# A change to a kernel

A Trainium2 kernel in raw Bass. Each change is traced through the code before it is run; then its result is given, and at the end why.

## The inputs

From the reference program:

~~~python
D_MODEL = 1024
BATCH = 1
SEQ = 512
DEPTH = 1
GRID_W = 64
CTX_LEN = 256
RET_HEADS = 4
RET_DK = 128
RET_DV = 128
RET_CHUNK = 128
GLA_HEADS = 4
GLA_DK = 64
GLA_DV = 128
GLA_RANK = 16
GLA_TAU = 16.0
GLA_CHUNK = 64
RET_WIDTH = RET_HEADS * RET_DV
GLA_WIDTH = GLA_HEADS * GLA_DV
D_MIX = RET_WIDTH + GLA_WIDTH
D_FF = 2816
N_MOD = 9
ROPE_BASE = 10000.0
EPS = 1e-6
IN_WIDTHS = (RET_HEADS * RET_DK, RET_HEADS * RET_DK, RET_WIDTH, RET_WIDTH,
             GLA_HEADS * GLA_DK, GLA_HEADS * GLA_DK, GLA_WIDTH, GLA_WIDTH, GLA_RANK, GLA_RANK)
IN_COLS = sum(IN_WIDTHS)
IN_SPLITS = tuple(int(v) for v in np.cumsum(IN_WIDTHS)[:-1])
DEPTH_2 = 2
N_MIXERS = 4
F32 = jnp.float32
ML_HEADS = 4
ML_DK = 256
ML_DV = 512
ML_QK = ML_HEADS * ML_DK
ML_INNER = ML_HEADS * ML_DV
ML_CHUNK = 64
ML_SPLITS = (ML_QK, 2 * ML_QK, 2 * ML_QK + ML_INNER, 2 * ML_QK + 2 * ML_INNER, 2 * ML_QK + 3 * ML_INNER)
ML_PROJ = 2 * ML_QK + 3 * ML_INNER + 4 * ML_HEADS
AT_HEADS = 16
def setup_inputs(seed=0):
    out = dict(first_inputs(seed))
    for name, value in second_inputs(seed + 1).items():
        if name != "x":
            out[name + "_2"] = value
    return out
def setup_inputs(seed=0):
    import zlib
    import numpy as np
    out = dict(_drawn_inputs(seed))
    spreads = {}
    factors = {'norm1_w': 6.663,
     'norm2_w': 2.946,
     'ret_norm_w': 7.98,
     'gla_gate_w_f': 2.861,
     'gla_gate_w_b': 2.686,
     'gla_norm_w': 8.0,
     'norm3_w': 7.101,
     'ada_b_2': 3.734,
     'norm_g_2': 8.0,
     'ml_head_g_2': 8.0,
     'at_q_g_2': 8.0,
     'at_k_g_2': 8.0,
     'at_sink_2': 8.0}
    for name, (base, spread) in spreads.items():
        noise = np.random.default_rng([zlib.crc32(name.encode()), seed]).standard_normal(out[name].shape)
        drawn = base * np.exp(spread * noise) if base else spread * noise
        out[name] = jnp.asarray(drawn.astype(out[name].dtype))
    for name, factor in factors.items():
        out[name] = (out[name] * factor).astype(out[name].dtype)
    return out
~~~

## The kernel

This version passes the check below. Parts that the changes do not touch are left out, as marked.

~~~python
import numpy as np
D = 1024
T = 768
C = 256
L = 512
EPS = 1e-6
NEG = -3.0e38
FFN_GROUPS = [(0, 3), (3, 3), (6, 3), (9, 2)]
G1 = 3 * 1024
RQ, RK, RV, RG, GQ, GK, GV, GG, GR = 0, 512, 1024, 1536, 2048, 2304, 2560, 3072, 3584
MQ, MK, MV, MO, MZ, MG = 0, 1024, 2048, 4096, 6144, 8192
AQ, AK, AV, AZ = 0, 1024, 1280, 1536
# ... lines 13 to 83 left out
    at, o = {}, 0
    for n, w in sizes:
        at[n] = (o, w)
# ... lines 87 to 166 left out
    def up(self, *key):
        self.first.n += self.step
        self.value[key] = self.first.n
        return self.sem, self.step
    def also(self, *key):
        self.value[key] = self.first.n
    def at(self, *key):
        return (self.sem, self.value[key]) if self.first.counted else (self.sem, 0)
    def last(self):
        return self.sem, self.first.n
# ... lines 177 to 183 left out
def build(nc, wts, vec, con, conds, xin, cin, cin2, out):
# ... lines 185 to 189 left out
    MUL, ADD, SUB, MAX, MIN = ALU.mult, ALU.add, ALU.subtract, ALU.max, ALU.min
# ... lines 191 to 197 left out
    def at(name, shape, dt, off):
        return nc.alloc_sbuf_tensor_at(name, shape, dt, offset=base + off)
# ... lines 200 to 241 left out
    ones, ident, blk64, perm = (con0[:, 128 * i:128 * i + 128] for i in range(4))
    def V(n, i=0, w=1):
        return vecs[:, VEC[n][0] + i:VEC[n][0] + i + w]
    bank = [stack.enter_context(nc.psum_tensor(f"ps{i}", [128, 512], F32)) for i in range(8)]
# ... lines 246 to 261 left out
    W_OF = {chunks[n][0:2] + (chunks[n][3],): m for m, n in enumerate(big)}
# ... lines 263 to 294 left out
    emptied = [None] * 8
    def empty(pe, *banks):
        for b in banks:
            if emptied[b]:
                s, key = emptied[b]
                pe.wait_ge(*s.at(*key))
                emptied[b] = None
    def by_features(pe, m, b, sh, sl, lat, ctx, ready=None, mid=None):
        nk, h, l = parts(m)
        pe.wait_ge(*w_low.at(m))
        empty(pe, *([b[0], b[1]] if lat else []), *([b[2]] if ctx else []))
        if ready:
            for k in range(nk):
                ready(0, k)
                for f in range(2):
                    for a, (w, s) in enumerate(((h, sh), (l, sh), (h, sl))):
                        i = pe.matmul(bank[b[f]][:, :], w[:, k, 128 * f:128 * f + 128], s[:, k, LAT], start=k == 0 and a == 0,
                                      stop=k == nk - 1 and a == 2, skip_group_check=True)
            i.then_inc(*gemm.up(m, 0))
            gemm.also(m, 1)
            gemm.also(m)
            if mid:
                mid()
            if ctx:
                for f in range(2):
                    for k in range(nk):
                        ready(1, k)
                        for a, (w, s) in enumerate(((h, sh), (l, sh), (h, sl))):
                            i = pe.matmul(bank[b[2]][:, 256 * f:256 * f + 256], w[:, k, 128 * f:128 * f + 128], s[:, k, CTX],
                                          start=k == 0 and a == 0, stop=k == nk - 1 and a == 2, skip_group_check=True)
                i.then_inc(*gemm.up(m))
            return
        for f in range(2):
            cols = slice(128 * f, 128 * f + 128)
            for k in range(nk):
                for a, (w, s) in enumerate(((h, sh), (h, sl), (l, sh))):
                    st, en = k == 0 and a == 0, k == nk - 1 and a == 2
                    if ctx:
                        i = pe.matmul(bank[b[2]][:, 256 * f:256 * f + 256], w[:, k, cols], s[:, k, CTX], start=st, stop=en,
                                      skip_group_check=True)
                    if lat:
                        i = pe.matmul(bank[b[f]][:, :], w[:, k, cols], s[:, k, LAT], start=st, stop=en, skip_group_check=True)
            i.then_inc(*gemm.up(m, f))
            if f == 0 and mid:
                mid()
        gemm.also(m)
# ... lines 341 to 353 left out
    def idle_products(pe, b, n):
        empty(pe, b)
        for _ in range(n):
            pe.matmul(bank[b][:, :], ones, con0[:, :], start=True, stop=True, skip_group_check=True)
    squared = signal("squared")
    sums_added = signal("sums_added")
    sums_out = signal("sums_out")
    root = signal("root")
    rstd = signal("rstd")
# ... lines 363 to 380 left out
    def square_tile(act, z, k, tokens):
# ... lines 382 to 385 left out
        act.activation((z.sq[k % 2] if k else z.acc)[:, r], x[:, k, r], ACT.Square).then_inc(*squared.up(z.n, k))
# ... lines 387 to 393 left out
    def column_sums(pe, n, acc, lo, b, ready, idle=0):
        s, key = ready
        if idle:
            idle_products(pe, b, idle)
        pe.wait_ge(*s.at(*key))
# ... lines 399 to 401 left out
        i.then_inc(*sums_out.up(n))
        emptied[b] = rstd, (n, 0)
    def rstd_columns(dve, n, b, t0, t1, count, slot):
        c = cb[:, slot, t0:t1]
        dve.wait_ge(*sums_out.at(n))
        dve.tensor_scalar(c, bank[b][:, t0:t1], 1.0 / count, EPS, MUL, ADD).then_inc(*rstd.up(n, 0))
        dve.wait_ge(*root.at(n))
        dve.reciprocal(c, c).then_inc(*rstd.up(n))
    def root_columns(act, n, t0, t1, slot):
        c = cb[:, slot, t0:t1]
        act.wait_ge(*rstd.at(n, 0))
        act.activation(c, c, ACT.Sqrt).then_inc(*root.up(n))
    def diagonals(dve, dg, slot, t0, t1):
        n = t1 - t0
        shp = [128, n, 128]
        return dve.tensor_tensor(dg[:, 128 * t0:128 * t1].rearrange("p (t n) -> p t n", t=n), ident.unsqueeze(1).broadcast_to(shp),
                                 cb[:, slot, t0:t1].unsqueeze(2).broadcast_to(shp), MUL)
    def norm_diagonals(dve, n, dg, lo, slot):
        dve.wait_ge(*rstd.last())
# ... lines 421 to 423 left out
    def norm_spread(pe, n, dg, lo, before=0, after=0):
# ... lines 425 to 428 left out
        pe.matmul(bank[6][:, :], ones, dg[:, LAT], start=True, stop=True, skip_group_check=True).then_inc(*spread.up(n, 0))
        emptied[6] = scaled, (n, 0, 7)
        if lo == 0:
            empty(pe, 7)
            pe.wait_ge(*diag.at(n, 1))
            pe.matmul(bank[7][:, CTX], ones, dg[:, CTX], start=True, stop=True, skip_group_check=True).then_inc(*spread.up(n, 1))
# ... lines 435 to 468 left out
    def gain(dve, i, wname, w0, M, part, ctx=True):
# ... lines 470 to 508 left out
    def start_act(act):
# ... lines 510 to 513 left out
        act.activation(cs1[:, :, :], V("c1", 0, 16).rearrange("p (k s) -> p k s", s=2), ACT.Silu).then_inc(*cond.up(1))
# ... lines 515 to 583 left out
    def load_direct(sp, d):
        if d < len(small):
            if d >= 3:
                u = Side(1, d - 3) if d - 3 < 56 else Side(2, d - 59)
                sp.wait_ge(*mod.at(*u.key))
# ... lines 589 to 642 left out
    def ffn_pe(pe, n, norm):
# ... lines 644 to 648 left out
        for p0, np_ in FFN_GROUPS:
            for p in range(p0, p0 + np_):
                ready = (lambda c, k: pe.wait_ge(*h_low.at(norm, c, k))) if p == 0 else None
# ... lines 652 to 661 left out
            def ready(c, k):
                if c == 0:
                    p = p0 + k // 2
                    if p == p0 + np_ - 1:
                        pe.wait_ge(*u_low.at(n, p, k % 2))
                    else:
                        pe.wait_ge(*u_low_pool.at(n, p, k % 2))
# ... lines 669 to 689 left out
    def ffn_act(act, n, norm):
# ... lines 691 to 702 left out
        for p0, np_ in FFN_GROUPS:
            for p in range(p0, p0 + np_):
# ... lines 705 to 728 left out
                for f in range(2):
                    k = 2 * (p - p0) + f
                    if k == 0 and p0:
                        act.wait_ge(*gemm.at(W_OF[f"ffn{n}_w2", 2 * prev, 768]))
# ... lines 733 to 814 left out
    def add_to_x(dve, w, b, m, gate, ctx, *key):
        for f in range(2):
            k = 2 * m + f
            dve.wait_ge(*gemm.at(w, f))
            dve.scalar_tensor_tensor(x[:, k, LAT], bank[b[f]][:, :], gate(k, 0), x[:, k, LAT], MUL, ADD).then_inc(*resid.up(*key, m, f))
            resid.also(key[0], "lat", k)
            resid.also(key[0], "x", k)
        if ctx:
            dve.wait_ge(*gemm.at(w))
            for f in range(2):
                k = 2 * m + f
                dve.scalar_tensor_tensor(x[:, k, CTX], bank[b[2]][:, 256 * f:256 * f + 256], gate(k, 1), x[:, k, CTX], MUL,
                                         ADD).then_inc(*resid.up(*key, m, 2))
# ... lines 828 to 861 left out
    def tail_pe(pe, name, k0, sh, sl, z, ready, beside):
# ... lines 863 to 875 left out
        pe.wait_ge(*w_low.at(tail_w(name, k0, 0)))
# ... lines 877 to 883 left out
        for i in range(2):
            for ft in range(0 if i else 3, 8):
                beside(i, ft)
                if i == 0 and ft == 4:
                    pe.wait_ge(*w_low.at(tail_w(name, k0, ft)))
# ... lines 889 to 900 left out
    def tail_square(act, name, z, i, ft):
# ... lines 902 to 905 left out
        act.activation((z.sq[ft % 2] if ft else z.acc)[:, p.cols], x[:, ft, p.cols], ACT.Square).then_inc(*squared.up(z.n, i, ft))
    def tail_sums(pool, z, i, after=None):
# ... lines 908 to 915 left out
    def part_sums_pe(pe, z, i):
# ... lines 917 to 921 left out
        j.then_inc(*sums_out.up(z.n, p.c))
        emptied[p.b] = rstd, (z.n, p.c, 0)
    def part_root_act(act, z, i):
        p = z.parts[i]
        c = cb[:, z.slot, p.t0:p.t1]
        act.wait_ge(*rstd.at(z.n, p.c, 0))
        act.activation(c, c, ACT.Sqrt).then_inc(*root.up(z.n, p.c))
    def part_factors_dve(dve, z, i):
        p = z.parts[i]
        c = cb[:, z.slot, p.t0:p.t1]
        dve.wait_ge(*sums_out.at(z.n, p.c))
        dve.tensor_scalar(c, bank[p.b][:, p.t0:p.t1], 1.0 / D, EPS, MUL, ADD).then_inc(*rstd.up(z.n, p.c, 0))
        dve.wait_ge(*root.at(z.n, p.c))
        dve.reciprocal(c, c).then_inc(*rstd.up(z.n, p.c))
        dve.wait_ge(*rstd.last())
        diagonals(dve, z.dg, z.slot, p.t0, p.t1).then_inc(*diag.up(z.n, p.c))
    def part_spread_pe(pe, z, i):
# ... lines 939 to 941 left out
        pe.matmul(bank[p.b][:, 0:p.n], ones, z.dg[:, p.cols], start=True, stop=True, skip_group_check=True).then_inc(*spread.up(z.n, p.c))
        emptied[p.b] = scaled, (z.n, p.c, 7)
# ... lines 944 to 963 left out
    def tail_act(act, name, k0, z, q, at, after=None):
# ... lines 965 to 1053 left out
    y_low = signal("y_low")
    y_low_pool = signal("y_low_pool")
# ... lines 1056 to 1064 left out
        emptied[b] = rope_raw, (nr,)
# ... lines 1066 to 1086 left out
    def values_act(act, w, b, dst, c1, *key):
        act.wait_ge(*gemm.at(w))
        for i in range(3):
            act.activation(dst[:, 2 * i:2 * i + 2, c1:c1 + 256], bank[b[i]][:, :].rearrange("p (t n) -> p t n", t=2),
                           ACT.Copy).then_inc(*values_out.up(*key, i))
# ... lines 1092 to 1109 left out
    def wide_values_act(act, w, dst, *key):
        for t in range(6):
            act.wait_ge(*gemm.at(w, t))
            act.activation(dst[:, t, :], bank[t][:, :], ACT.Copy).then_inc(*values_out.up(*key, t))
        high_part(act, w + 2)
    def gates_pe(pe, w, b, key, mid=None):
        by_features(pe, w, b, hh, hl, True, False, mid=mid)
        for f in range(2):
            emptied[b[f]] = gate_out, key + (f,)
    def gates_act(act, w, b, dst, j, key):
        for f in range(2):
            act.wait_ge(*gemm.at(w, f))
            act.activation(dst[:, 2 * j + f, :], bank[b[f]][:, :], ACT.Silu).then_inc(*gate_out.up(*key, f))
# ... lines 1123 to 1159 left out
        emptied[bb] = weighed, (h, jt)
# ... lines 1161 to 1182 left out
        emptied[ob] = head_out, (h,)
    def from_context_act(act, h):
        act.wait_ge(*head.at(h))
        if h >= 2:
            act.wait_ge(*y_low_pool.at("r", h - 2))
        act.activation(oo[h % 2][:, :], bank[2 + 3 * (h % 2)][:, :], ACT.Copy).then_inc(*head_out.up(h))
    MEAN = (0, 1, 3, 4)
    def centred_pe(pe, h):
        empty(pe, MEAN[h])
        pe.wait_ge(*head_out.at(h))
        pe.matmul(bank[MEAN[h]][:, :], ones, oo[h % 2][:, :], start=True, stop=True, skip_group_check=True).then_inc(*mean.up(h))
        emptied[MEAN[h]] = centred, (h,)
# ... lines 1195 to 1198 left out
    def centred_act(act, h):
        i = h % 2
        act.wait_ge(*centred.at(h))
        act.activation(vv[i][:, :], oo[i][:, :], ACT.Square).then_inc(*head_sq.up(h))
    def normed_head_pe(pe, h):
        empty(pe, MEAN[h])
        pe.wait_ge(*head_sq.at(h))
        pe.matmul(bank[MEAN[h]][:, :], ones, vv[h % 2][:, :], start=True, stop=True, skip_group_check=True).then_inc(*head_var.up(h))
        emptied[MEAN[h]] = head_eps, (h,)
    def normed_head_dve(dve, h):
        i = h % 2
        dve.wait_ge(*head_var.at(h))
        dve.tensor_scalar(vv[i][:, :], bank[MEAN[h]][:, :], 1.0 / 128, EPS, MUL, ADD).then_inc(*head_eps.up(h))
        dve.wait_ge(*gate_out.at("r", h // 2, h % 2))
        dve.scalar_tensor_tensor(oo[i][:, :], oo[i][:, :], V("ret_norm_w", h), rg[:, h, :], MUL, MUL).then_inc(*vstep.up())
        dve.wait_ge(*head_root.at(h))
        dve.reciprocal(vv[i][:, :], vv[i][:, :]).then_inc(*vstep.up())
        dve.wait_ge(*vstep.last())
        dve.tensor_tensor(oo[i][:, :], oo[i][:, :], vv[i][:, :], MUL).then_inc(*head_done.up(h))
    def normed_head_act(act, h):
        i = h % 2
        act.wait_ge(*head_eps.at(h))
        act.activation(vv[i][:, :], vv[i][:, :], ACT.Sqrt).then_inc(*head_root.up(h))
        act.wait_ge(*head_done.at(h))
        act.activation(yhs[:, h, :], oo[i][:, :], ACT.Copy).then_inc(*y_high.up("r", h))
    def normed_head_pool(pool, h):
        pool.wait_ge(*y_high.at("r", h))
        pool.tensor_tensor(yls[:, h, :], oo[h % 2][:, :], yhs[:, h, :].bitcast(F32), SUB).then_inc(*y_low_pool.up("r", h))
# ... lines 1227 to 1229 left out
    def key_rows_pe(pe, j, J):
# ... lines 1231 to 1235 left out
        for k in range(8):
            if j == 0 and J == 0:
                pe.wait_ge(*h_low.at(2, 1, k))
            for a, (u, s) in enumerate(((h, hh), (h, hl), (l, hh))):
# ... lines 1240 to 1244 left out
    def retention_pe(pe):
# ... lines 1246 to 1251 left out
        for j in range(2):
            by_features(pe, w_in(RK + 256 * j), SETS[j], hh, hl, True, False, (lambda c, k: pe.wait_ge(*h_low.at(2, 0, k))) if j == 0 else None)
        for f in range(2):
            rope_pe(pe, f, SETS[0][f])
        by_features(pe, w_in(RQ), SETS[0], hh, hl, True, False)
        for f in range(2):
            rope_pe(pe, 2 + f, SETS[1][f])
        by_features(pe, w_in(RQ + 256), SETS[1], hh, hl, True, False)
# ... lines 1260 to 1279 left out
        for jt in range(4):
            if jt == 2:
                idle_products(pe, 2, 2)
# ... lines 1283 to 1337 left out
    def retention_dve(dve):
        d8 = V("decay", 0, 8)
# ... lines 1340 to 1367 left out
        for jt in range(4):
# ... lines 1369 to 1396 left out
    gg = G_("g", [128, 4, L], 0)
# ... lines 1398 to 1418 left out
    gy, gyl = G_("y", [128, 4, L], 24576, F32R), G_("yl", [128, 4, L], 36864, F32R)
    gdg = G_("dg", [128, 4 * L], 8192)
    gsq = G_("sq", [128, 4, L], 73728)
    SIDES = ((0, C, 6), (C, T, 7))
    class Lat:
        def __init__(self, t):
            self.t = t
        def __getitem__(self, i):
            p, k, s = i
            return self.t[p, k, s.start - C:s.stop - C]
# ... lines 1429 to 1444 left out
    far_out = signal("far_out")
# ... lines 1446 to 1450 left out
    query_exp = signal("query_exp")
    query_decayed = signal("query_decayed")
    gla_state = signal("gla_state")
    gla_state_out = signal("gla_state_out")
    gla_head = signal("gla_head")
    gla_sq = signal("gla_sq")
    gla_scaled = signal("gla_scaled")
# ... lines 1458 to 1469 stand in the diff
                between(m)
    def outproj_act(act, name, k0, between, norm=None, tokens=None):
        for m in range(4):
            if norm:
                for k in (2 * m, 2 * m + 1):
                    square_tile(act, norm, k, tokens)
            high_part(act, W_OF[name, k0, 256 * m] + 2)
            between(m)
    def outproj_dve(dve, name, k0, gate, ctx, key, between, norm=None):
        for m in range(4):
            w = W_OF[name, k0, 256 * m]
            add_to_x(dve, w, SETS[m % 2], m, gate, ctx, key, 0)
# ... lines 1482 to 1485 left out
            between(m)
    def outproj_sp(sp, name, k0):
        for m in range(4):
            load_weights(sp, W_OF[name, k0, 256 * m] + 4)
# ... lines 1490 to 1492 left out
    def tiles_of(t):
        return t.rearrange("p (j n) -> p j n", j=4)
# ... lines 1495 to 1509 left out
    def spans_dve(dve, s):
# ... lines 1511 to 1517 left out
        shp = [128, 2, (T - lo) // (2 * m), m]
# ... lines 1519 to 1523 left out
        for n, P_, dst, src in (("Sf", "Pf", sfl, pfr[:, :, :, m - 1:m]), ("Sb", "Pb", sbr, pbl[:, :, :, 0:1]),
# ... lines 1525 to 1530 left out
            dve.tensor_tensor(dst, dst, src.broadcast_to(shp), ADD).then_inc(*span_sum.up(s, n))
# ... lines 1532 to 1541 left out
    def within_dve(dve, s):
        msk = gc["lev"][:, 128 * (s + 1):128 * (s + 2)].bitcast(mybir.dt.uint32).unsqueeze(1).broadcast_to([128, 4, 128])
        for h in range(4):
            dve.wait_ge(*level.at(s, h))
            dve.wait_ge(*(level_masked.at(s - 1, h) if s else pairs_own_out.at(h)))
            dve.copy_predicated(Wd[:, h, :, :], msk, tiles_of(bank[6 + h % 2][:, :])).then_inc(*level_masked.up(s, h))
    def log_gates_pe(pe, m):
        if m < 2:
            for c in (2 * m, 2 * m + 1):
                d, hp = c // 2, c % 2
                idle_products(pe, 2, 1)
# ... lines 1553 to 1557 left out
    def log_gates_dve(dve, m):
        if m < 2:
            for c in (2 * m, 2 * m + 1):
                for lo, hi_, bb in SIDES:
                    dve.wait_ge(*gate_logit.at(c, lo))
                    dve.tensor_scalar(zs[c][:, lo:hi_], bank[bb][:, 0:hi_ - lo], V("gate_b", c), None, ADD).then_inc(*gate_raw.up(c, lo))
# ... lines 1564 to 1577 left out
    def gla_sp(sp):
# ... lines 1579 to 1581 left out
        outproj_sp(sp, "w_out", 0)
        for w in GVW + [w_in(GG), w_in(GG + 256)]:
            load_weights(sp, w + 4)
        outproj_sp(sp, "w_out", 4)
    def narrow_pe(pe, w, consumer):
        nk, h, l = parts(w)
        pe.wait_ge(*w_low.at(w))
        empty(pe, 6, 7)
        for k in range(8):
            for a, (u, s) in enumerate(((h, hh), (h, hl), (l, hh))):
                st_, en = k == 0 and a == 0, k == 7 and a == 2
                pe.matmul(bank[6][:, CTX], u[:, k, :], s[:, k, CTX], start=st_, stop=en, skip_group_check=True)
                i = pe.matmul(bank[7][:, :], u[:, k, :], s[:, k, LAT], start=st_, stop=en, skip_group_check=True)
# ... lines 1595 to 1605 stand in the diff
        centred_pe(pe, 3)
        idle_products(pe, 2, 3)
        by_features(pe, w_in(GQ), SETS[0], hh, hl, True, False)
        for f in range(2):
            emptied[f] = q_out, (f,)
        normed_head_pe(pe, 3)
        by_features(pe, w_in(GK), SETS[1], hh, hl, True, True)
        for i in range(3):
            emptied[3 + i] = k_out, (i,)
        def ready(pe):
            pe.wait_ge(*y_low_pool.at("r", 3))
        def between(m):
# ... lines 1618 to 1621 left out
        outproj_pe(pe, "w_out", 0, Lat(yhs), Lat(yls), ready, False, "ret", between)
        pe.wait_ge(*k_out.at(2))
        for h in range(4):
            hp, r0, bb = h // 2, 64 * (h % 2), 6 + h % 2
            if h == 2:
                idle_products(pe, 2, 3)
# ... lines 1628 to 1634 left out
        def next_level():
            s = next(levels)
            if s == 0:
                idle_products(pe, 2, 3)
# ... lines 1639 to 1644 left out
        for s in (7, 8):
            EQ_, EK_ = spots[s - 7]
            if s == 7:
                idle_products(pe, 0, 6)
            pe.wait_ge(*span_key.at(s))
            for h in range(4):
                hp, r0 = h // 2, 64 * (h % 2)
                ks, qq = EK_[r0:r0 + 64, hp, :], EQ_[r0:r0 + 64, hp, :]
                if s == 7:
                    empty(pe, h)
                    for n, (jt, it) in enumerate(FAR):
# ... lines 1656 to 1658 left out
                    emptied[h] = far_out, (7, h)
                else:
                    for half in range(2):
                        bb = 2 * (h % 2) + half
                        empty(pe, bb)
                        for n in range(2):
                            jt = 2 * half + n
                            i = pe.matmul(bank[bb][:, 256 * n:256 * n + 256], ks[:, 128 * jt:128 * jt + 128],
# ... lines 1667 to 1673 stand in the diff
            empty(pe, d)
            pe.wait_ge(*key_decayed.at(d))
            for J in range(2):
                for hp in range(2):
                    i = pe.transpose(bank[d][:, 256 * J + 128 * hp:256 * J + 128 * hp + 128], kx[:, d, hp, 128 * J:128 * J + 128], ident)
            i.then_inc(*key_turned.up(d))
            emptied[d] = key_turned_out, (d,)
        own_pe(pe, 1)
        for d in range(2):
            bb = 2 + d
            empty(pe, bb)
            pe.wait_ge(*key_turned_out.at(d))
            for hp in range(2):
                for J in range(2):
                    i = pe.matmul(bank[bb][:, 256 * hp:256 * hp + 256], kxt[:, d, J, 128 * hp:128 * hp + 128], gv[:, J, 256 * hp:256 * hp + 256],
                                  start=J == 0, stop=J == 1, skip_group_check=True)
# ... lines 1690 to 1727 stand in the diff
        high_part(act, w_in(GR) + 2)
        for lo, hi_, bb in SIDES:
            act.wait_ge(*gemm.at(w_in(GR)))
            act.activation(rk[:, lo:hi_], bank[bb][0:48, 0:hi_ - lo], ACT.Copy).then_inc(*rank.up("narrow", lo))
        normed_head_act(act, 2)
        centred_act(act, 3)
        for f in range(2):
# ... lines 1735 to 1744 left out
        outproj_act(act, "w_out", 0, lambda m: log_gates_act(act, m))
# ... lines 1746 to 1755 left out
        for j in range(2):
            spans_act(act, next(levels))
            gates_act(act, w_in(GG + 256 * j), SETS[j], gg, j, ("g", j))
        spans_act(act, 8)
        for h in range(4):
            act.wait_ge(*far.at(7, h))
            for n, (jt, it) in enumerate(FAR):
                act.activation(W[:, h, jt, 128 * it:128 * it + 128], bank[h][:, 128 * n:128 * n + 128], ACT.Copy).then_inc(*far_out.up(7, h))
        for h in range(4):
            act.wait_ge(*level_masked.at(6, h))
            for jt in range(4):
                act.activation(W[:, h, jt, 128 * jt:128 * jt + 128], Wd[:, h, jt, :], ACT.Copy).then_inc(*far_out.up("own", h))
        for h in range(4):
            for half in range(2):
                act.wait_ge(*far.at(8, h, half))
                act.activation(W[:, h, 2 * half:2 * half + 2, 256 - 256 * half:512 - 256 * half],
                               bank[2 * (h % 2) + half][:, :].rearrange("p (j n) -> p j n", j=2), ACT.Copy).then_inc(*far_out.up(8, h, half))
# ... lines 1773 to 1775 left out
        for d, P_, n in ((0, Pf, "Pf"), (1, Pb, "Pb")):
            act.wait_ge(*span_sum.at(8, n))
            act.activation(qs[d][:, :, :], P_[:, :, LAT], ACT.Exp, scale=1.0 / 16).then_inc(*query_exp.up(d))
        for d in range(2):
            act.wait_ge(*key_turned.at(d))
            act.activation(kxt[:, d, :, :], bank[d][:, :].rearrange("p (j n) -> p j n", j=2), ACT.Copy).then_inc(*key_turned_out.up(d))
# ... lines 1782 to 1793 stand in the diff
        outproj_act(act, "w_out", 4, lambda m: None, norm3, lambda e, k: e.wait_ge(*resid.at("gla", "x", k)))
    def gla_dve(dve):
        low_part(dve, w_in(GR) + 2)
        normed_head_dve(dve, 2)
        centred_dve(dve, 3)
        low_part(dve, w_in(GQ) + 2)
        normed_head_dve(dve, 3)
        low_part(dve, w_in(GK) + 2)
        outproj_dve(dve, "w_out", 0, lambda k, s: M1[:, 40 + k, s:s + 1], False, "ret", lambda m: log_gates_dve(dve, m))
        dve.wait_ge(*table_in["g"].at(0))
        dve.wait_ge(*gate_log.at(3))
        for h in range(4):
            dve.wait_ge(*pairs_own.at(h))
            dve.tensor_tensor(Wd[:, h, :, :], tiles_of(bank[6 + h % 2][:, :]), gc["lev"][:, 0:128].unsqueeze(1).broadcast_to([128, 4, 128]),
# ... lines 1808 to 1816 left out
            next_level()
            next_level()
            low_part(dve, GVW[j] + 2)
        for j in range(2):
            next_level()
            low_part(dve, w_in(GG + 256 * j) + 2)
        spans_dve(dve, 8)
# ... lines 1824 to 1842 stand in the diff
            if h % 2 == 0:
                dve.wait_ge(*y_high.at("g", h))
                dve.tensor_tensor(gyl[:, h, :], gg[:, h, :], gy[:, h, :].bitcast(F32), SUB).then_inc(*y_low.up("g", h))
        outproj_dve(dve, "w_out", 4, lambda k, s: M1[:, 40 + k, s:s + 1], False, "gla", lambda m: None, norm3)
    def gla_pool(pool):
        normed_head_pool(pool, 2)
        normed_head_pool(pool, 3)
# ... lines 1850 to 1855 left out
        for h in (1, 3):
            pool.wait_ge(*y_high.at("g", h))
            pool.tensor_tensor(gyl[:, h, :], gg[:, h, :], gy[:, h, :].bitcast(F32), SUB).then_inc(*y_low_pool.up("g", h))
# ... lines 1859 to 1863 left out
    def norm3_act(act):
        act.wait_ge(*sums_out.at(3))
# ... lines 1866 to 1884 left out
    def two_squares(act, k):
        act.wait_ge(*resid.at("ffn2", "x", k))
        for i in range(2):
# ... lines 1888 to 1890 left out
            act.activation((Two.sq[j] if k else Two.acc[i])[:, :], x[:, k, LAT], ACT.Square,
                           **({"scale": V("final_norm_w", k)} if i else {})).then_inc(*squared.up("two", k, i))
# ... lines 1893 to 1899 left out
    def context_act(act):
        act.dma_start(m_place, m_source).then_inc(*table_in["m"].up(0))
        act.wait_ge(*cin2_in.at(0))
        for k in range(8):
            if k >= 3:
                act.wait_ge(*sums_added.at("ctx", k - 2))
            act.activation((c_sq[k % 2] if k else c_acc)[:, :], x[:, k, CTX], ACT.Square).then_inc(*squared.up("ctx", k))
# ... lines 1907 to 1911 left out
            dve.tensor_tensor(c_acc[:, :], c_acc[:, :], c_sq[k % 2][:, :], ADD).then_inc(*sums_added.up("ctx", k))
    def context_end_pe(pe):
        pe.wait_ge(*sums_added.at("ctx", 7))
        empty(pe, 7)
        for t in range(2):
            i = pe.matmul(bank[7][:, t:t + 1], c_acc[:, 128 * t:128 * t + 128], ones[:, 0:1], start=True, stop=True, skip_group_check=True)
        i.then_inc(*sums_out.up("ctx"))
        emptied[7] = rstd, ("ctx", 0)
    def norm4_pe(pe):
        idle_products(pe, 7, 5)
        for i in range(2):
            pe.wait_ge(*sums_added.at("two", 7, i))
            for t in range(4):
                j = pe.matmul(bank[7][:, 4 * i + t:4 * i + t + 1], Two.acc[i][:, 128 * t:128 * t + 128], ones[:, 0:1], start=True, stop=True,
                              skip_group_check=True)
        j.then_inc(*sums_out.up("two"))
        emptied[7] = rstd, ("two", 1)
        norm_spread(pe, 4, Two.dg, 0, 3, 1)
    def norm4_act(act):
        r1, r2 = cb[:, R1_SLOT, 2:6], cb[:, R2_SLOT, 2:6]
        act.wait_ge(*rstd.at("two", 0))
        act.activation(r1, r1, ACT.Sqrt).then_inc(*root.up("two", 0))
        act.wait_ge(*rstd.at("two", 2))
        act.activation(r2, r2, ACT.Sqrt).then_inc(*root.up("two", 1))
        modulate_act(act, mod4, lambda e: e.wait_ge(*gains.at("final")))
    def norm4_dve(dve):
# ... lines 1938 to 1940 left out
        dve.tensor_tensor(G[:, 3, :, 0], G[:, 3, :, 0], V("final_norm_w", 0, 8), MUL).then_inc(*gains.up("final"))
        r1, r2 = cb[:, R1_SLOT, 2:6], cb[:, R2_SLOT, 2:6]
        dve.wait_ge(*sums_out.at("two"))
        dve.tensor_scalar(r1, bank[7][:, 0:4], 1.0 / D, EPS, MUL, ADD).then_inc(*rstd.up("two", 0))
        dve.wait_ge(*root.at("two", 0))
        dve.reciprocal(r1, r1).then_inc(*rstd.up("two", "r1"))
        dve.wait_ge(*rstd.last())
        dve.tensor_tensor(r2, r1, r1, MUL).then_inc(*vstep.up())
        dve.wait_ge(*vstep.last())
        dve.scalar_tensor_tensor(r2, bank[7][:, 4:8], 1.0 / D, r2, MUL, MUL).then_inc(*rstd.up("two", 1))
        dve.wait_ge(*rstd.last())
        dve.tensor_scalar(r2, r2, EPS, None, ADD).then_inc(*rstd.up("two", 2))
        dve.wait_ge(*root.at("two", 1))
        dve.reciprocal(r2, r2).then_inc(*vstep.up())
        dve.wait_ge(*vstep.last())
        dve.tensor_tensor(r2, r2, r1, MUL).then_inc(*vstep.up())
        dve.wait_ge(*rstd.at("ctx"))
# ... lines 1958 to 2015 left out
    m_dist = gla_diag.handed_on()
# ... lines 2017 to 2032 left out
    m_out = gla_head.handed_on()
    m_sq = gla_sq.handed_on()
    m_gated = gla_scaled.handed_on()
# ... lines 2036 to 2039 left out
    def ml(c):
        return W_OF["ml_w_in", 0, c]
    def ml_values(h, j):
        return W_OF["ml_w_in", 4 * j, MV + 512 * h]
# ... lines 2044 to 2054 left out
    def gate_scans_dve(dve):
        low_part(dve, ml(MG) + 2)
        dve.wait_ge(*gemm.at(ml(MG)))
        for lo, hi_, bb in SIDES:
            dve.tensor_scalar(LI[:, lo:hi_], bank[bb][0:8, 0:hi_ - lo], V("ml_bi")[0:8, :], None, ADD).then_inc(*m_gates.up("i", lo))
            dve.tensor_scalar(LF[:, lo:hi_], bank[bb][32:40, 0:hi_ - lo], V("ml_bf")[32:40, :], None, ADD).then_inc(*m_gates.up("narrow", lo))
# ... lines 2061 to 2092 left out
    def gate_columns_pe(pe):
        for rows_, dst, b_ in COLUMNS:
            if b_ == 6:
                idle_products(pe, b_, 3)
            empty(pe, b_)
            pe.wait_ge(*(m_scan.at("C") if b_ == 6 else m_max.at()))
            for J in range(6):
                i = pe.transpose(bank[b_][:, 8 * J:8 * J + 8], rows_[:, 128 * J:128 * J + 128], ident[0:8, 0:8])
# ... lines 2101 to 2106 left out
    def first_norm_pe(pe):
        empty(pe, 6)
        pe.wait_ge(*final_diag.at(0))
        pe.matmul(bank[6][:, :], ones, EM[:, LAT], start=True, stop=True, skip_group_check=True).then_inc(*final_spread.up(0))
        emptied[6] = resid, ("final", 7)
    def first_norm_dve(dve):
        dve.wait_ge(*rstd.at("two", "r1"))
        diagonals(dve, EM, R1_SLOT, 2, 6).then_inc(*final_diag.up(0))
        dve.wait_ge(*final_spread.at(0))
        for k in range(8):
            dve.scalar_tensor_tensor(x[:, k, LAT], x[:, k, LAT], V("final_norm_w", k), bank[6][:, :], MUL, MUL).then_inc(*resid.up("final", k))
# ... lines 2118 to 2158 left out
    def products_pe(pe, h):
        pe.wait_ge(*m_qk_out.at(h, MQ, 2))
        for n, (J, lo, hi_) in enumerate(PAIRS):
# ... lines 2162 to 2168 left out
    def products_dve(dve, h):
        dve.wait_ge(*m_weight.at(h, 1))
        for n, (J, lo, hi_) in enumerate(PAIRS):
# ... lines 2172 to 2192 left out
        ctx = {0: [xw0], 1: [wpart(0, 128, C), wpart(1, 128, C)]} if d == 0 else {0: [xdiag(0), wpart(1, 0, 128)], 1: [xdiag(1)]}
# ... lines 2194 to 2198 left out
        emptied[b_] = m_den_out, (h, d)
    def denominators_dve(dve, h, d):
# ... lines 2201 to 2208 left out
        dve.reciprocal(c, c).then_inc(*vstep.up())
        dve.wait_ge(*vstep.last())
        diagonals(dve, rows[d], DEN_SLOT[d], 0, 6).then_inc(*m_den_diag.up(h, d))
    def den_spread_pe(pe, h, d):
        empty(pe, 6, 7)
        pe.wait_ge(*m_den_diag.at(h, d))
        pe.matmul(bank[6][:, :], ones, rows[d][:, LAT], start=True, stop=True, skip_group_check=True).then_inc(*m_den_spread.up(h, d, C))
        pe.matmul(bank[7][:, CTX], ones, rows[d][:, CTX], start=True, stop=True, skip_group_check=True).then_inc(*m_den_spread.up(h, d, 0))
        emptied[6] = m_den_rows, (h, d, C)
        emptied[7] = m_den_rows, (h, d, 0)
# ... lines 2219 to 2238 left out
    def normalise_dve_backward(dve, h):
        dve.wait_ge(*m_den_rows.at(h, 1, C))
        dve.tensor_tensor(xlats, xlats, RB[:, LAT].unsqueeze(1).broadcast_to([128, 2, 512]), MUL).then_inc(*m_norm_w.up(h, 1))
# ... lines 2242 to 2253 left out
    def outgate_act(act, h, j, z):
        w, b = outgate_w(h, j, z), SETS[j]
        if not z and h and j == 0:
            act.wait_ge(*y_low_pool.at("m", h - 1, 3))
            act.wait_ge(*y_low.at("m", h - 1, 2))
# ... lines 2259 to 2286 left out
    def sums_of_output_dve(dve, h):
        rstd_columns(dve, ("m", h), 6, 0, 6, 512, OUT_SLOT)
        dve.wait_ge(*rstd.last())
        diagonals(dve, EM, OUT_SLOT, 0, 6).then_inc(*m_out_diag.up(h))
    def normed_output_pe(pe, h):
        empty(pe, 6, 7)
        pe.wait_ge(*m_out_diag.at(h))
        pe.matmul(bank[6][:, :], ones, EM[:, LAT], start=True, stop=True, skip_group_check=True).then_inc(*m_out_spread.up(h, C))
        pe.matmul(bank[7][:, CTX], ones, EM[:, CTX], start=True, stop=True, skip_group_check=True).then_inc(*m_out_spread.up(h, 0))
        emptied[6] = m_y, (h, 3, C)
        emptied[7] = m_y, (h, 3, 0)
    def normed_output_dve(dve, h):
        dve.wait_ge(*m_out_spread.at(h, 0))
        for m in range(4):
            dve.tensor_tensor(og[:, m, LAT], og[:, m, LAT], bank[6][:, :], MUL).then_inc(*m_y.up(h, m, C))
            dve.tensor_tensor(og[:, m, CTX], og[:, m, CTX], bank[7][:, CTX], MUL).then_inc(*m_y.up(h, m, 0))
            if m % 2 == 0:
                dve.wait_ge(*y_high.at("m", h, m))
                dve.tensor_tensor(myl[:, m, :], og[:, m, :], myh[:, m, :].bitcast(F32), SUB).then_inc(*y_low.up("m", h, m))
# ... lines 2306 to 2310 left out
    def normed_output_pool(pool, h):
        for m in (1, 3):
            pool.wait_ge(*y_high.at("m", h, m))
            pool.tensor_tensor(myl[:, m, :], og[:, m, :], myh[:, m, :].bitcast(F32), SUB).then_inc(*y_low_pool.up("m", h, m))
# ... lines 2315 to 2328 left out
    def mixed_values_act(act, h):
        for m in range(4):
# ... lines 2331 to 2336 left out
            act.activation(sqd[:, LAT], bank[b[0]][:, :], ACT.Square).then_inc(*m_sq.up(h, m, C))
            act.activation(sqd[:, CTX], bank[b[2]][:, CTX], ACT.Square).then_inc(*m_sq.up(h, m, 0))
# ... lines 2339 to 2349 left out
    def last_head_act(act):
        for m in range(5):
            if m < 4:
# ... lines 2353 to 2358 left out
                act.activation(sqd[:, LAT], bank[b[0]][:, :], ACT.Square).then_inc(*m_sq.up(3, m, C))
                act.activation(sqd[:, CTX], bank[b[2]][:, CTX], ACT.Square).then_inc(*m_sq.up(3, m, 0))
# ... lines 2361 to 2390 left out
        dve.tensor_tensor(og[:, m, LAT], og[:, m, LAT], bank[6][:, :], MUL).then_inc(*m_gated.up("last", m))
    def last_low_dve(dve, m):
        dve.wait_ge(*y_high.at("m", 3, m, C))
        dve.tensor_tensor(myl[:, m, LAT], og[:, m, LAT], myh3[:, m, LAT].bitcast(F32), SUB).then_inc(*y_low.up("m", 3, m, C))
    def last_low_pool(pool, m):
        pool.wait_ge(*y_high.at("m", 3, m, C))
        pool.tensor_tensor(myl[:, m, LAT], og[:, m, LAT], myh3[:, m, LAT].bitcast(F32), SUB).then_inc(*y_low_pool.up("m", 3, m, C))
    def last_project_pe(pe):
# ... lines 2399 to 2409 left out
        def ready(i, k):
            if i == 0:
                pe.wait_ge(*y_low.at("m", 3, k, 0))
            elif k != 2:
                pe.wait_ge(*y_low_pool.at("m", 3, k, C))
            else:
                pe.wait_ge(*y_low.at("m", 3, k, C))
# ... lines 2417 to 2437 left out
    def ml_pe(pe):
        for h in range(4):
            if h:
                gate_rows_pe(pe, h, 0)
            for j, c0 in enumerate(HEAD_W):
                fresh = h == 0 and j == 0
                by_features(pe, ml(c0 + 256 * h), SETS[j], hh, hl, True, True, (lambda c, k: pe.wait_ge(*h_low.at(4, c, k))) if fresh else None)
# ... lines 2445 to 2462 left out
            if h:
                def ready(pe):
                    pe.wait_ge(*y_low.at("m", h - 1, 2))
                    pe.wait_ge(*y_low_pool.at("m", h - 1, 3))
# ... lines 2467 to 2661 left out
    def keys_raw_act(act):
        g = V("at_k_g")
        act.wait_ge(*gemm.at(at_in(AK)))
        for m in range(2):
            for cols, src in ((LAT, bank[m][:, :]), (CTX, bank[2][:, 256 * m:256 * m + 256])):
                act.activation(kraw[m][:, cols], src, ACT.Identity, scale=g).then_inc(*a_raw.up("k", m))
                act.activation(ksq[m][:, cols], src, ACT.Square).then_inc(*a_square.up("k", m))
    KEY_BANKS = ((6, 7, 2), (0, 1, 2))
    def keys_raw_emptied():
        emptied[0] = a_square, ("k", 0)
        emptied[1] = a_square, ("k", 1)
        emptied[2] = a_square, ("k", 1)
# ... lines 2674 to 2678 left out
        emptied[b] = a_eps, ("k", m, c)
# ... lines 2680 to 2683 left out
        emptied[b] = a_sin, ("k", m)
    def keys_begin_dve(dve):
        for m in range(2):
            b = KEY_BANKS[m]
            dve.wait_ge(*a_mean.at("k", m, 0))
            dve.tensor_scalar(ksq[m][:, LAT], bank[b[0]][:, :], 1.0 / 64, EPS, MUL, ADD).then_inc(*a_eps.up("k", m, 0))
# ... lines 2690 to 2693 left out
            dve.tensor_scalar(ksq[m][:, CTX], bank[b[2]][:, CTX], 1.0 / 64, EPS, MUL, ADD).then_inc(*a_eps.up("k", m, 1))
# ... lines 2695 to 2699 left out
    def keys_begin_act(act):
        for m in range(2):
            act.wait_ge(*a_eps.at("k", m, 1))
            act.activation(ksq[m][:, :], ksq[m][:, :], ACT.Sqrt).then_inc(*a_root.up("k", m))
    def keys_end_dve(dve):
        for m in range(2):
# ... lines 2706 to 2710 left out
            dve.reciprocal(q_[:, :], q_[:, :]).then_inc(*vstep.up())
# ... lines 2712 to 2733 left out
    def queries_act(act, j, m):
# ... lines 2735 to 2738 left out
        act.activation(araw[m][:, :], bank[m][:, :], ACT.Identity, scale=V("at_q_g")).then_inc(*a_raw.up(j, m))
        act.activation(asq[m][:, :], bank[m][:, :], ACT.Square).then_inc(*a_square.up(j, m))
# ... lines 2741 to 2744 left out
        for I in range(4):
# ... lines 2746 to 2752 left out
        emptied[m] = a_sin, (j, m)
# ... lines 2754 to 2767 left out
    def factors_dve(dve, j, end):
        r = rqs[j][:, :]
        if end:
            dve.wait_ge(*a_root.at(j))
            dve.reciprocal(r, r).then_inc(*vstep.up())
        else:
            dve.wait_ge(*a_mean.at(j, 1))
            dve.tensor_scalar(r, bank[4][:, 0:16], 1.0 / 64, EPS, MUL, ADD).then_inc(*a_eps.up(j))
    def factors_act(act, j):
        r = rqs[j][:, :]
        act.wait_ge(*a_eps.at(j))
        act.activation(r, r, ACT.Sqrt, scale=64.0).then_inc(*a_root.up(j))
# ... lines 2780 to 2784 left out
    class Item:
# ... lines 2786 to 2881 left out
        def weights_dve(self, dve):
# ... lines 2883 to 2886 left out
            dve.reciprocal(self.rd, self.s1).then_inc(*vstep.up())
# ... lines 2888 to 3228 left out
        emptied[b] = None
# ... lines 3230 to 3247 left out
def lay_out(inp):
# ... lines 3249 to 3264 left out
    heads = [4 * (2 * gp + e) + n for gp in range(2) for n in range(4) for e in range(2)]
# ... lines 3266 to 3270 left out
    for n, k0, nk, c0, nc_, _ in plan_chunks():
# ... lines 3272 to 3325 left out
~~~

## The check

Each version is built for the chip and then run in the instruction-level simulator with its race detector on. The run must end, and the outputs must be finite and agree with the reference within bounds. A version can fail by a data race, a semaphore race, a deadlock, NaN or inf, wrong values, a read of memory that it has not written, or a refusal by the build. The simulator fills memory that was never written with NaN and refuses most reads of bytes that still belong to an earlier tile.

## Change 1, to the kernel above

~~~diff
--- before.py
+++ after.py
@@ -1458,12 +1458,12 @@
     gla_diag = signal("gla_diag")
     gla_spread = signal("gla_spread")
     gla_done = signal("gla_done")
-    def outproj_pe(pe, name, k0, yh, yl, ready, ctx, key, between=None):
+    def outproj_pe(pe, name, k0, yh, yl, ready, ctx, key, between=None, tile_ready=None):
         for m in range(4):
             b = SETS[m % 2]
-            if m == 0:
+            if m == 0 and ready:
                 ready(pe)
-            by_features(pe, W_OF[name, k0, 256 * m], b, yh, yl, True, ctx)
+            by_features(pe, W_OF[name, k0, 256 * m], b, yh, yl, True, ctx, tile_ready if m == 0 else None)
             for i in range(3 if ctx else 2):
                 emptied[b[i]] = resid, (key, 0, m, i)
             if between:
@@ -1595,11 +1595,14 @@
         i.then_inc(*gemm.up(w))
         emptied[6] = consumer, ("narrow", 0)
         emptied[7] = consumer, ("narrow", C)
-    def own_pe(pe, h):
-        empty(pe, 4 + h)
-        for jt in range(4):
+    def own_pe(pe, h, jts=range(4)):
+        if jts[0] == 0:
+            pe.wait_ge(*far_out.at(8, h, 1))
+            empty(pe, 4 + h)
+        for jt in jts:
             pe.matmul(bank[4 + h][:, :], gv[:, 2 + jt, 128 * h:128 * h + 128], W[:, h, jt, :], start=jt == 0, stop=False, skip_group_check=True)
     FAR = ((0, 1), (1, 0), (2, 3), (3, 2))
+    NORM_HEADS = ((0, 3), (3, 4))
     def gla_pe(pe):
         narrow_pe(pe, w_in(GR), rank)
         normed_head_pe(pe, 2)
@@ -1667,7 +1670,6 @@
                                           qq[:, 256 - 256 * half:512 - 256 * half], start=True, stop=True, skip_group_check=True)
                         i.then_inc(*far.up(8, h, half))
                         emptied[bb] = far_out, (8, h, half)
-        pe.wait_ge(*far_out.at(8, 3, 1))
         pe.wait_ge(*values_out.at("g", 5))
         own_pe(pe, 0)
         for d in range(2):
@@ -1690,38 +1692,42 @@
             i.then_inc(*gla_state.up(d))
             emptied[bb] = gla_state_out, (d,)
         own_pe(pe, 2)
-        own_pe(pe, 3)
         pe.wait_ge(*gla_state_out.at(1))
         pe.wait_ge(*query_decayed.at(1))
-        for h in range(4):
+        def from_states(h):
             hp, r0 = h // 2, 64 * (h % 2)
             for d in range(2):
                 i = pe.matmul(bank[4 + h][:, :], stt[r0:r0 + 64, d, hp, 128 * (h % 2):128 * (h % 2) + 128], qs[d][r0:r0 + 64, hp, :],
                               start=False, stop=d == 1, skip_group_check=True)
             i.then_inc(*gla_head.up(h))
             emptied[4 + h] = gla_scaled, (h,)
-        empty(pe, 0)
-        for h in range(4):
-            if h == 1 or h == 2:
-                idle_products(pe, 1, 1)
-            pe.wait_ge(*gla_sq.at(h))
-            for i in range(4):
-                j = pe.matmul(bank[0][:, 4 * h + i:4 * h + i + 1], gsq[:, h, 128 * i:128 * i + 128], ones[:, 0:1], start=True, stop=True,
-                              skip_group_check=True)
-        j.then_inc(*sums_out.up("g"))
-        emptied[0] = rstd, ("g", 0)
-        idle_products(pe, 1, 1)
-        for h in range(4):
+        def sums(heads, *key):
+            for h in heads:
+                pe.wait_ge(*gla_sq.at(h))
+                for i in range(4):
+                    j = pe.matmul(bank[3][:, 4 * h + i:4 * h + i + 1], gsq[:, h, 128 * i:128 * i + 128], ones[:, 0:1], start=True, stop=True,
+                                  skip_group_check=True)
+            j.then_inc(*sums_out.up("g", *key))
+        def spread_head(h):
             empty(pe, h)
             pe.wait_ge(*gla_diag.at(h))
             pe.matmul(bank[h][:, :], ones, gdg[:, 512 * h:512 * h + 512], start=True, stop=True,
                       skip_group_check=True).then_inc(*gla_spread.up(h))
             emptied[h] = gla_done, (h,)
-        idle_products(pe, 6, 4)
-        def ready(pe):
-            pe.wait_ge(*y_low.at("g", 2))
-            pe.wait_ge(*y_low_pool.at("g", 3))
-        outproj_pe(pe, "w_out", 4, Lat(gy), Lat(gyl), ready, False, "gla")
+        for h in range(3):
+            from_states(h)
+        own_pe(pe, 3, range(2))
+        empty(pe, 3)
+        sums(range(3), 0)
+        own_pe(pe, 3, range(2, 4))
+        from_states(3)
+        sums((3,), 1)
+        emptied[3] = rstd, ("g", 1, 0)
+        for h in range(4):
+            spread_head(h)
+        def tile_ready(c, k):
+            pe.wait_ge(*(y_low_pool if k % 2 else y_low).at("g", k))
+        outproj_pe(pe, "w_out", 4, Lat(gy), Lat(gyl), None, False, "gla", None, tile_ready)
     def gla_act(act):
         act.dma_start(lev_place, lev_source).then_inc(*table_in["g"].up(0))
         act.dma_start(gw[:, :], con[0:48, NCON:NCON + 256]).then_inc(*table_in["gw"].up(0))
@@ -1782,12 +1788,16 @@
         for d in range(2):
             act.wait_ge(*gla_state.at(d))
             act.activation(stt[:, d, :, :], bank[2 + d][:, :].rearrange("p (j n) -> p j n", j=2), ACT.Copy).then_inc(*gla_state_out.up(d))
-        for h in range(4):
-            act.wait_ge(*gla_head.at(h))
-            act.activation(gsq[:, h, :], bank[4 + h][:, :], ACT.Square).then_inc(*gla_sq.up(h))
         c = cb[:, 0:3, :].rearrange("p a b -> p (a b)")[:, 0:16]
-        act.wait_ge(*rstd.at("g", 0))
-        act.activation(c, c, ACT.Sqrt).then_inc(*root.up("g"))
+        for n, (h0, h1) in enumerate(NORM_HEADS):
+            for h in range(h0, h1):
+                act.wait_ge(*gla_head.at(h))
+                act.activation(gsq[:, h, :], bank[4 + h][:, :], ACT.Square).then_inc(*gla_sq.up(h))
+            if n:
+                act.wait_ge(*rstd.at("g", 0, 0))
+                act.activation(c[:, 0:12], c[:, 0:12], ACT.Sqrt).then_inc(*root.up("g", 0))
+        act.wait_ge(*rstd.at("g", 1, 0))
+        act.activation(c[:, 12:16], c[:, 12:16], ACT.Sqrt).then_inc(*root.up("g", 1))
         for h in range(4):
             act.wait_ge(*gla_done.at(h))
             act.activation(gy[:, h, :], gg[:, h, :], ACT.Copy).then_inc(*y_high.up("g", h))
@@ -1824,19 +1834,21 @@
         for d in range(2):
             dve.wait_ge(*key_exp.at(d))
             dve.tensor_tensor(kx[:, d, :, :], kx[:, d, :, :], kk[:, :, CTX], MUL).then_inc(*key_decayed.up(d))
-        for h in range(4):
-            dve.wait_ge(*gla_sq.at(h))
-            dve.scalar_tensor_tensor(gg[:, h, :], bank[4 + h][:, :], V("gla_norm_w", h), gg[:, h, :], MUL, MUL).then_inc(*gla_scaled.up(h))
         c = cb[:, 0:3, :].rearrange("p a b -> p (a b)")[:, 0:16]
-        dve.wait_ge(*sums_out.at("g"))
-        dve.tensor_scalar(c, bank[0][:, 0:16], 1.0 / 128, EPS, MUL, ADD).then_inc(*rstd.up("g", 0))
-        dve.wait_ge(*root.at("g"))
-        dve.reciprocal(c, c).then_inc(*rstd.up("g"))
-        dve.wait_ge(*rstd.last())
         shp = [128, 4, 128]
-        for h in range(4):
-            dve.tensor_tensor(tiles_of(gdg[:, 512 * h:512 * h + 512]), ident.unsqueeze(1).broadcast_to(shp),
-                              c[:, 4 * h:4 * h + 4].unsqueeze(2).broadcast_to(shp), MUL).then_inc(*gla_diag.up(h))
+        for n, (h0, h1) in enumerate(NORM_HEADS):
+            for h in range(h0, h1):
+                dve.wait_ge(*gla_sq.at(h))
+                dve.scalar_tensor_tensor(gg[:, h, :], bank[4 + h][:, :], V("gla_norm_w", h), gg[:, h, :], MUL, MUL).then_inc(*gla_scaled.up(h))
+            cc = c[:, 4 * h0:4 * h1]
+            dve.wait_ge(*sums_out.at("g", n))
+            dve.tensor_scalar(cc, bank[3][:, 4 * h0:4 * h1], 1.0 / 128, EPS, MUL, ADD).then_inc(*rstd.up("g", n, 0))
+            dve.wait_ge(*root.at("g", n))
+            dve.reciprocal(cc, cc).then_inc(*rstd.up("g", n))
+            dve.wait_ge(*rstd.last())
+            for h in range(h0, h1):
+                dve.tensor_tensor(tiles_of(gdg[:, 512 * h:512 * h + 512]), ident.unsqueeze(1).broadcast_to(shp),
+                                  c[:, 4 * h:4 * h + 4].unsqueeze(2).broadcast_to(shp), MUL).then_inc(*gla_diag.up(h))
         for h in range(4):
             dve.wait_ge(*gla_spread.at(h))
             dve.tensor_tensor(gg[:, h, :], gg[:, h, :], bank[h][:, :], MUL).then_inc(*gla_done.up(h))
~~~

### Trace

1. Hunks in order.
 - `outproj_pe`: `ready` may be None, and a new `tile_ready` goes into `by_features` for m == 0.
 - `own_pe(h, jts)`: a per-head wait on `far_out (8, h, 1)`; `empty(4 + h)` only when the range starts at 0. New constant `NORM_HEADS = ((0, 3), (3, 4))`.
 - `gla_pe`: the single wait on `far_out (8, 3, 1)` goes.
 - `gla_pe` tail: sums move from bank 0 to bank 3 in two groups (columns 0:12 and 12:16); `own_pe(3)` is split; idle products go; spreads stay on banks 0 to 3.
 - `gla_act`: squares 0, 1, 2, then 3, then two Sqrt pieces of `c`.
 - `gla_dve`: two groups of scale, rstd, reciprocal and diagonals.

2. Does `by_features` accept `tile_ready`? In the `if ready:` branch it calls `ready(0, k)` with ctx False, so k = 0..3 if the chunk holds four tiles. k = 0 waits `y_low ("g", 0)`, k = 1 `y_low_pool ("g", 1)`, k = 2 `y_low ("g", 2)`, k = 3 `y_low_pool ("g", 3)`. DVE increments `y_low` for `h % 2 == 0`, and the pool increments `y_low_pool` for `for h in (1, 3)`. Each of these waits for `y_high` first, so `gy` is also written. For m = 1..3 the tiles were already awaited at m = 0. The branch gives `gemm.up(m, 0)` with `also(m, 1)` and `also(m)`, and `add_to_x` waits on `(w, f)`. Names and values agree.

3. Is the moved `far_out` wait enough for `own_pe`? ACT writes W in the order `(7, h)` for all heads, `("own", h)` for all heads, then `(8, h, half)`. The value at `(8, h, 1)` counts all earlier increments, so every printed write of head h's W is included. `own_pe(0)` waits `(8, 0, 1)`, `own_pe(1)` waits `(8, 1, 1)`, and the first half of `own_pe(3)` waits `(8, 3, 1)`. The second half, jts 2 and 3, follows on the same engine and needs no wait. `gv` keeps `values_out ("g", 5)`.

4. What else did the removed wait cover? Transposes into banks 0 and 1 call `empty(pe, d)`. The last users of those banks at level 8 were h = 2, so the keys are `far_out (8, 2, 0)` and `(8, 2, 1)`. The states call `empty` on banks 2 and 3, last used by h = 3, so they wait `(8, 3, 0)` and `(8, 3, 1)`. Each bank has its own wait.

5. Does the accumulation in bank 7 survive the split? `own_pe(3, range(2))` has start at jt = 0; jts 2 and 3 have start False; `from_states(3)` closes with stop at d == 1. Between them, `sums(range(3), 0)` starts matmuls only in bank 3. The Trainium skill's PSUM page says a first matmul clears the written-bits of its own 2 KiB bank over the quadrants it writes, so bank 7 keeps its bits and the sum continues.

6. Can the three engines block one another? PE issues states 0, 1, 2, half of head 3, then waits `gla_sq(0..2)`. ACT squares these after `gla_head(0..2)`. With n = 0 ACT does no Sqrt and goes on to `gla_head(3)`. DVE scales heads 0..2, takes `sums_out ("g", 0)`, writes `rstd ("g", 0, 0)` and waits `root ("g", 0)`. PE, with no wait on DVE's rstd, finishes head 3; ACT squares it and takes the Sqrt of `c[:, 0:12]`. DVE then forms reciprocals and diagonals 0..2, scales head 3, and awaits `sums_out ("g", 1)`. PE raises that after `gla_sq(3)`. ACT gets `rstd ("g", 1, 0)`. No cycle appears.

7. Is `c` handled safely? ACT touches 0:12 between DVE's write and reciprocal, with `rstd ("g", 0, 0)` and `root ("g", 0)` ordering both sides. DVE's second piece is 12:16, disjoint bytes. Before the diagonals, `dve.wait_ge(*rstd.last())` covers the reciprocal on the same engine.

8. Is bank 3 free for the sums? `empty(pe, 3)` waits `gla_state_out (1,)`, ACT's read of the state. It is called once, before the first group.
 - Group 0, h = 0, 1, 2: columns 0..11 by twelve matmuls, then `sums_out.up("g", 0)`.
 - Group 1, h = 3: columns 12..15, preceded only by `pe.wait_ge(*gla_sq.at(3))`.
 DVE reads group 0 with `dve.tensor_scalar(cc, bank[3][:, 0:12], ...)`, after `sums_out ("g", 0)`, and signals `rstd ("g", 0, 0)`. Which wait puts PE's columns 12..15 after that read?

9. The candidates are as follows. PE's waits after `sums_out ("g", 0)` and before column 12 are none in `own_pe(3, range(2, 4))`, since `jts[0]` is 2; none in `from_states(3)`; then `gla_sq(3)`. That increment comes from ACT's square of head 3, issued after `act.wait_ge(*gla_head.at(3))`. In ACT's order the wait on `rstd ("g", 0, 0)` stands under `if n:` after the head loop, thus after square 3. So `gla_sq(3)` carries no knowledge of DVE's read. `emptied[3] = rstd, ("g", 1, 0)` is set only after group 1 and protects only the spread. No chain runs from the DVE read to the PE write.

10. Is it a conflict although the columns differ? The operands share bank 3 and all four quadrants. The PSUM page says a TensorE write and a VectorE read in the same bank and quadrant at once raise a collision even at disjoint columns, and that guarding is by bank × quadrant, not by address. In the replaced version all sixteen columns were finished before the one read, so it had no such pair. Usually the interval favours the read: PE has four 512-column matmuls and ACT a square in between. But DVE must first finish scaling head 2 and earlier work, and no semaphore bounds it.

11. Remaining places. Spread h = 3 reuses bank 3 after `rstd ("g", 1, 0)`, DVE's last read there; banks 0 and 1 wait `key_turned_out`, and bank 2 waits `gla_state_out (0,)`. DVE's read of `bank[4 + h]` still follows ACT's, by `gla_sq(h)`. `gdg` heads 0..2 may now be written before `gla_head(3)`: `root ("g", 0)` follows ACT's wait on `gla_head(3)`, so in fact all W, `gv` and state reads are complete by then. `gsq(0..2)` is now written while `own_pe(3)` runs; the placements of W and `gv` are in left-out lines.

12. Weighing. Waits, values and accumulation groups hold, and no deadlock is seen. The one defect the printed lines show is PE's write to bank 3 columns 12:16 against DVE's read of columns 0:12, unordered by any semaphore. A race detector that works by bank should report it. One that compares only bytes, or only the times of this run, could miss it, which leaves some chance of passing. The forecast is a data race in the form of a PSUM bank conflict.

Verdict before the run: it fails with a data race (chance of passing: 30 in 100).

### Result

The version failed with a data race.

~~~text
PsumBankConflict: PSUM bank conflict (core 0): PE WRITE(ps3) and the earlier DVE READ(ps3) both use PSUM bank 3, partitions 0-31, and nothing orders them: the earlier instruction is DVE instruction #654 and engine PE is only synchronized with DVE instructions through #650.
Prior Instruction I-17706 : DVE TensorScalarPtr wait:S[s_sums_out]>=4 out=[dt.float32@cb_71_set:[[48, 128], [1, 12]]] in=[dt.float32@ps3_set:[[512, 128], [1, 12]], 0.0078125, 0.000001] op0=AluOpType.mult reverse0=False op1=AluOpType.add reverse1=False apply_transpose=False is_tensor_scalar_addr=False is_scalar_tensor_tensor=False is_tensor_tensor_scan=False negate_second_output=False  update:S[s_rstd]++1
Current Instruction I-5908 :  PE Matmult wait:S[s_gla_sq]>=4 out=[dt.float32@ps3_set+12:[[512, 128], [1, 1]]] in=[dt.float32@con0_61_set:[[512, 128], [1, 1]], dt.float32@g_sq_161_set+1536:[[2048, 128], [1, 128]]] start_tensor_calc=True stop_tensor_calc=True tile_size=(128, 128) tile_position=(0, 0) 
~~~

## Trying a fix

Steps 8 to 10 found this fault. The DVE read, instruction #654, waits `s_sums_out` >= 4 and reads `ps3` columns 0:12; the PE write at `ps3_set+12` waits only `s_gla_sq` >= 4, with PE synchronized through #650. `rstd ("g", 0, 0)` must precede `sums((3,), 1)`, keeping the split.

~~~diff
--- before.py
+++ after.py
@@ -1722,4 +1722,5 @@
         own_pe(pe, 3, range(2, 4))
         from_states(3)
+        pe.wait_ge(*rstd.at("g", 0, 0))
         sums((3,), 1)
         emptied[3] = rstd, ("g", 1, 0)
~~~

`rstd ("g", 0, 0)` is raised by the reading instruction itself, so column 12 is written after the read. DVE reaches it from `sums_out ("g", 0)` and `gla_sq(0..2)`, before its wait on `root ("g", 0)`, and PE has issued head 3's products by then, so no cycle forms. No semaphore count changes. The remaining risk is a later conflict hidden by this stop, in the spreads, `gdg` or the per-tile `y_low` waits; the printed orders there look closed. Chance of passing: 86 in 100.

The patched version passed the check.

The run confirms that PE's wait on `rstd ("g", 0, 0)`, raised by the reading instruction itself, orders the write at column 12 after the read, and that no later fault was hidden behind it; the patched version was not run on a chip. The patch cures the fault. It gives up only the overlap of head 3's sums with the first read and keeps both groups and the split of `own_pe(3)`.

## Why change 1 failed

The rule is by bank and partition quadrant, as the Trainium skill's PSUM page says: disjoint columns of one bank do not separate a TensorE write from a VectorE read. Before the change, one `sums_out` followed all sixteen columns in bank 0, so PE had no sum left to write there when DVE read. By the same page, a chip that overlapped the two accesses would raise `PSUM_COLLISION` and could return wrong sums; whether they overlap there is not run.

The trace in hindsight. The forecast was right, and steps 8 to 10 decided it. One clause is false: step 11 says that `gdg` heads 0..2 may be written before `gla_head(3)`. The rest of its own sentence corrects this, since DVE's diagonals wait for `root ("g", 0)`, which ACT raises after its wait on `gla_head(3)`. The result settles the doubt in step 12: for accesses to PSUM by two different engines, the checker goes by bank and partition quadrant, not by bytes alone. Step 11's early writing of `gsq(0..2)` beside `own_pe(3)` rested on left-out placements; the patched version keeps that order and passed. Step 2's count of four tiles was conditional on a left-out chunk size.

To carry over. When PSUM work is split so that two engines access different columns of the same bank in a shared partition quadrant, as in a DVE read of the first sums and a later PE write of the rest, look for a wait that orders the later access after the earlier one; disjoint columns do not separate them.
